# A change to a kernel

A Trainium2 kernel in raw Bass. Each change is traced through the code before it is run; then its result is given, and at the end why.

## The inputs

From the reference program:

~~~python
D_MODEL = 1024
BATCH = 1
SEQ = 256
DEPTH = 1
HEAD_DIM = 64
Q_BLOCK = 128
RMS_EPS = 1e-6
NEG_INF = -1e30
FORCE_SCORE = 1e9
N_BUCKETS = 32
BUCKET_EXACT = 16
BUCKET_MAX_DIST = 2048
A_HEADS = 4
A_CMP_LEN = 32
A_CMP_STRIDE = 16
A_PHI_HIDDEN = 128
A_SEL_BLOCK = 64
A_SEL_TOPK = 16
A_WINDOW = 512
B_GROUPS = ((128, 1), (512, 4), (2048, 16))
B_HEADS_PER_GROUP = 2
B_HEADS = B_HEADS_PER_GROUP * len(B_GROUPS)
C_HEADS = 4
D_HEADS = 4
D_Q_LORA = 256
D_KV_LORA = 128
D_NOPE = 64
D_ROPE = 32
D_VDIM = 64
ROPE_THETA = 10000.0
D_FF = 2816
FFN_CONV_WIDTH = 3
N_BRANCHES = 4
IN_SPLITS = (
    A_HEADS * HEAD_DIM,
    6 * HEAD_DIM,
    3 * A_HEADS,
    3 * B_HEADS * HEAD_DIM,
    3 * C_HEADS * HEAD_DIM,
    C_HEADS,
    D_Q_LORA,
    D_KV_LORA,
    D_ROPE,
)
D_IN = sum(IN_SPLITS)
A_OUT = A_HEADS * HEAD_DIM
B_OUT = B_HEADS_PER_GROUP * HEAD_DIM
C_OUT = C_HEADS * HEAD_DIM
D_OUT = D_HEADS * D_VDIM
DEPTH_2 = 2
CHUNK = 64
N_MEM = 256
EPS = 1e-6
IDX_HEADS = 8
def setup_inputs(seed=0):
    out = dict(first_inputs(seed))
    for name, value in second_inputs(seed + 1).items():
        if name != "x":
            out[name + "_2"] = value
    return out
def setup_inputs(seed=0):
    import zlib
    import numpy as np
    out = dict(_drawn_inputs(seed))
    spreads = {}
    factors = {'mla_q_norm': 3.219,
     'l0_ffn1_norm_2': 7.658,
     'l0_mix_norm_2': 3.895,
     'l0_a_q_norm_2': 8.0,
     'l0_a_k_norm_2': 8.0,
     'l0_idx_k_norm_2': 6.261,
     'l0_b_q_norm_2': 8.0,
     'l0_b_k_norm_2': 8.0,
     'l0_b_lq1_2': 8.0,
     'l0_b_lk1_2': 8.0,
     'l0_b_lq2_2': 21.416,
     'l0_b_subln_2': 8.0,
     'l0_mem_norm_2': 8.0,
     'l0_mem_src_norm_2': 8.0,
     'l0_mem_q_norm_2': 8.0,
     'l0_mem_k_norm_2': 8.0,
     'l0_ffn2_norm_2': 8.0,
     'l1_ffn1_norm_2': 8.0,
     'l1_mix_norm_2': 8.0,
     'l1_c_q_norm_2': 8.0,
     'l1_c_k_norm_2': 8.0,
     'l1_c_rel_bias_2': 4.272,
     'l1_mem_norm_2': 8.0,
     'l1_mem_src_norm_2': 8.0,
     'l1_mem_q_norm_2': 8.0,
     'l1_mem_k_norm_2': 8.0,
     'l1_ffn2_norm_2': 32.293,
     'l0_b_lk2_2': 8.0}
    for name, (base, spread) in spreads.items():
        noise = np.random.default_rng([zlib.crc32(name.encode()), seed]).standard_normal(out[name].shape)
        drawn = base * np.exp(spread * noise) if base else spread * noise
        out[name] = jnp.asarray(drawn.astype(out[name].dtype))
    for name, factor in factors.items():
        out[name] = (out[name] * factor).astype(out[name].dtype)
    return out
~~~

## The kernel

This version passes the check below. Parts that the changes do not touch are left out, as marked.

~~~python
import math
import numpy as np
import concourse.bass as bass
from concourse import mybir
F32 = mybir.dt.float32
F32R = mybir.dt.float32r
ACT = mybir.ActivationFunctionType
ALU = mybir.AluOpType
AX = mybir.AxisListType
P = 128
S = 256
NB = S // P
D = 1024
KT = D // P
DH = 64
# ... lines 16 to 20 left out
HALF = 512
# ... lines 22 to 39 left out
        self.at, self.n = {}, 0
# ... lines 41 to 48 left out
PARAM = Columns(mla_q=2, mla_kv=1, a_q=1, a_k=1, idx_k=1, b_q=1, b_k=1, subln=1, c_q=1, c_k=1,
# ... lines 50 to 86 left out
        self.first, self.count, self.width = first, count, width
        self.per = SLOT // width
        self.slots = -(-count // self.per)
# ... lines 90 to 102 left out
def first_in_columns():
    h64 = lambda base, i: list(range(base + 64 * i, base + 64 * i + 64))
    a_q, kv, b, c = 0, 256, 652, 1804
    tiles = []
# ... lines 107 to 109 left out
    for base in (b, b + 384):
        for t in range(3):
            tiles += h64(base, 2 * t) + h64(base, 2 * t + 1)
    for base in (c, c + 256):
        for t in range(2):
            tiles += h64(base, 2 * t) + h64(base, 2 * t + 1)
    rows = (h64(kv, 3) + h64(kv, 5) + list(range(640, 652)) + list(range(b + 768, b + 1152))
            + list(range(c + 512, c + 768)) + list(range(2572, 2576)) + list(range(2576, 2992)))
    return tiles, rows
def even_in_columns():
    r = lambda a, n: list(range(a, a + n))
    main = r(0, 512) + r(512, 512) + r(1536, 512) + r(2120, 512) + r(2632, 512) + r(1024, 512) + r(3144, 512)
    return main, r(2048, 64) * 2 + r(2112, 8)
# ... lines 123 to 129 stand in the diff
        if layer == 0:
# ... lines 131 to 137 stand in the diff
        out[name] = Matrix(first, count, width)
        first += out[name].slots
    return out, first
def pack_stream(x):
    plan, slots = stream_plan()
# ... lines 143 to 147 left out
    tiles, rows = first_in_columns()
# ... lines 149 to 159 left out
    for layer in range(2):
# ... lines 161 to 177 left out
        for i, piece in enumerate(pieces[name]):
# ... lines 179 to 181 left out
def pack_params(x):
# ... lines 183 to 191 left out
    for layer in range(2):
# ... lines 193 to 197 left out
    pos = x["nsa_cmp_pos"][0].T
# ... lines 199 to 206 left out
def pack_rows(x):
    first = [x[n][0] for n in ("norm_attn_pre", "norm_ffn_pre", "norm_attn_post", "norm_ffn_post")]
# ... lines 209 to 214 left out
NAMES = ["squares_ready", "sums_ready", "means_ready", "roots_ready", "rows_scaled", "tiles_turned",
         "turned_by_act", "turned_by_dve", "highs_ready", "banks_filled", "drained_by_act", "drained_by_dve",
# ... lines 217 to 227 left out
class Core:
    def __init__(self, nc, stream):
        self.nc = nc
        self.plan, self.slots = stream_plan()
# ... lines 232 to 242 left out
        self.xh = t("xh", [P, KT, S], F32R)
        self.xl = t("xl", [P, KT, S], F32R)
# ... lines 245 to 255 left out
        xn = self.xn_at = self.top
        self.xn = t("xn", [P, NB, D])
# ... lines 258 to 266 left out
        self.gain = t("gain", [P, 2, D])
# ... lines 268 to 271 left out
        self.param = t("param", [P, PARAM.n])
# ... lines 273 to 277 left out
        self.ident = CONST(self.const, "ident")
        self.products = self.u[:, 1, 2600:3368].rearrange("p (b g h d) -> p b g h d", b=NB, g=3, h=2)
        self.bank = [nc.alloc_psum_tensor(f"bank{i}", [P, HALF], F32) for i in range(8)]
        sem = nc.alloc_semaphore
        self.slot_loaded = [sem(f"slot_loaded{i}") for i in range(RING)]
        self.high_split, self.low_split, self.slot_used = sem("high_split"), sem("low_split"), sem("slot_used")
# ... lines 284 to 294 left out
    def over(self, name, shape, dtype, at):
        return self.nc.alloc_sbuf_tensor_at(name, shape, dtype, offset=at)
    def split_high(self, act, last):
        for n in range(self.act_next, min(last + LEAD, self.slots - 1) + 1):
            act.wait_ge(self.slot_loaded[n % RING], 16 * (n // RING + 1))
            act.activation(self.high[:, n % RING, :], self.raw[:, n % RING, :], ACT.Copy).then_inc(self.high_split, 1)
            self.act_next = n + 1
    def split_low(self, dve, last):
        for n in range(self.dve_next, min(last + LEAD, self.slots - 1) + 1):
            dve.wait_ge(self.high_split, n + 1)
            if n in self.unsplit:
                dve.drain().then_inc(self.low_split, 1)
                self.dve_next = n + 1
                continue
            dve.tensor_tensor(self.low[:, n % RING, :], self.raw[:, n % RING, :],
                              self.high[:, n % RING, :].bitcast(F32), ALU.subtract).then_inc(self.low_split, 1)
            self.dve_next = n + 1
    def piece(self, pe, m, i, width=None):
        if i % m.per == 0:
            pe.wait_ge(self.low_split, m.slot(i) + 1)
        at, r = m.offset(i), m.slot(i) % RING
        cut = slice(at, at + (width or m.width))
        return self.high[:, r, cut], self.low[:, r, cut]
    def release(self, instruction, m, i):
        if m.ends_slot(i):
            instruction.then_inc(self.slot_used, 1)
    def finish_output(self, instruction, m, i, s):
        instruction.then_inc(self.slot_used if m.ends_slot(i) else s["banks_filled"], 1)
    def wait_output(self, engine, m, i, s, others):
        if m.ends_slot(i):
            engine.wait_ge(self.slot_used, m.slot(i) + 1)
        else:
            engine.wait_ge(s["banks_filled"], others)
def mm3(pe, out, left, right, start, stop):
    (lh, ll), (rh, rl) = left, right
    pe.matmul(out, lh, rh, start=start, stop=False)
    pe.matmul(out, lh, rl, start=False, stop=False)
    return pe.matmul(out, ll, rh, start=False, stop=stop)
def mm(pe, out, left, right, start, stop):
    return pe.matmul(out, left, right, start=start, stop=stop)
class Stage:
    def __init__(self, core):
        self.core = core
    def tensor(self, pe, s):
        pass
    def scalar(self, act, s):
        pass
# ... lines 342 to 345 left out
class Setup(Stage):
# ... lines 347 to 354 left out
    def tensor(self, pe, s):
        c = self.core
        pe.wait_ge(c.first_loaded, 16 * len(self.loads()))
        mm(pe, c.bank[0][0:10, 0:TOE], PARAM(c.param, "rel")[0:32], TABLE(self.table, "hot_rel")[0:32],
# ... lines 359 to 366 stand in the diff
        dve.tensor_copy(c.small_rows[0:12, 1, :], c.bank[1][0:12, 0:TOE]).then_inc(s["out_taken"], 1)
class Loads:
    def __init__(self, *pairs):
        self.pairs = pairs
    def start(self, core, pool):
        for dst, src in self.pairs:
# ... lines 373 to 381 left out
class Turn(Stage):
    def __init__(self, core, batches, base=0):
        super().__init__(core)
        self.base, self.batches = base, []
        cols = seg = group = 0
        for batch in batches:
            segments, groups = batch or ((), ())
            first = cols
# ... lines 390 to 404 left out
    def bank(self, g):
        return self.core.bank[self.base + g % 4]
    def turn_rows(self, pe, s, n):
        for g, need, sources, width, kind, dst, gain in self.batches[n][1]:
# ... lines 409 to 421 left out
        for i, src, factor, at in segments:
# ... lines 423 to 431 left out
        for g, need, sources, width, kind, dst, gain in self.batches[n][1]:
# ... lines 433 to 442 left out
    def scale_rows(self, dve, s, n, step):
        c = self.core
        segments, _, cols = self.batches[n]
        for i, src, factor, at in segments:
# ... lines 447 to 449 left out
            dve.tensor_reduce(c.stat[:, at], sq, AX.X, ALU.add).then_inc(s["sums_ready"], 1)
        if segments:
            dve.wait_ge(s["sums_ready"], segments[-1][0] + 1)
        for i, src, factor, at in segments:
# ... lines 454 to 460 left out
        for i, src, factor, at in segments:
# ... lines 462 to 468 left out
        for g, need, sources, width, kind, dst, gain in self.batches[n][1]:
# ... lines 470 to 488 left out
    def scalar(self, act, s):
        for n in range(len(self.batches)):
            self.square_rows(act, s, n)
            self.copy_high(act, s, n)
    def vector(self, dve, s):
        step = Steps(dve, s["dve_step"])
        for n in range(len(self.batches)):
            self.scale_rows(dve, s, n, step)
# ... lines 497 to 514 stand in the diff
        c = self.core
        pe.wait_ge(s["low_turned"], self.tiles)
        pe.wait_ge(s["wide_ready"], 1)
        for b in range(NB):
            last = pe.transpose(c.bank[7][:, b * P:(b + 1) * P], c.inv_wide[:, b, :], c.ident)
        last.then_inc(s["wide_turned"], 1)
# ... lines 521 to 531 stand in the diff
            act.activation(c.xn[:, b, :], self.rows[:, b, :], ACT.Square, accum_out=c.inv[:, b:b + 1])\
               .then_inc(s["norm_squares"], 1)
        act.wait_ge(s["norm_means"], 1)
        act.activation(c.inv[:, 0:2], c.inv[:, 0:2], ACT.Sqrt).then_inc(s["norm_roots"], 1)
# ... lines 536 to 542 stand in the diff
            else:
                i = dve.scalar_tensor_tensor(low, self.bank(k), self.gain[:, k:k + 1], high, ALU.mult, ALU.subtract)
            i.then_inc(s["low_turned"], 1)
        if not self.norm:
            return
        dve.wait_ge(s["norm_squares"], NB)
        dve.tensor_scalar(c.inv[:, 0:2], c.inv[:, 0:2], 1.0 / D, EPS, ALU.mult, ALU.add).then_inc(s["norm_means"], 1)
# ... lines 550 to 561 left out
class ProjectTurned(Stage):
# ... lines 563 to 565 left out
        self.m, self.tiles, self.source, self.loads = core.plan[name], tiles, source, loads
        self.last = [(t + 1) * KT - 1 for t in range(tiles)]
        self.others = [sum(not self.m.ends_slot(i) for i in self.last[:t + 1]) for t in range(tiles)]
    def gpsimd(self, pool, s):
        c = self.core
        for rows, n, heads in (("rel_rows", 0, 10), ("t5_rows", 1, 12)):
            pool.dma_start(self.dram[rows], c.small_rows[0:heads, n, :]).then_inc(c.bounced, 16)
# ... lines 573 to 575 left out
    def tensor(self, pe, s):
        c = self.core
        self.source.tensor(pe, s)
        for t in range(self.tiles):
            if t == 2:
                self.source.row(pe, s)
            if t >= 4:
# ... lines 583 to 589 stand in the diff
            c.finish_output(last, self.m, i, s)
    def scalar(self, act, s):
        self.source.scalar(act, s)
        self.core.split_high(act, self.m.slot(self.last[-1]))
    def vector(self, dve, s):
        c = self.core
        self.source.vector(dve, s, row=True)
# ... lines 597 to 603 left out
class Project(Stage):
    def __init__(self, core, x, jobs, loads=None, source=None, scale=False, batches=None):
        super().__init__(core)
        self.source, self.scale = source, scale
# ... lines 608 to 618 left out
    def tensor(self, pe, s):
        c = self.core
        xh, xl = self.x
        if self.source:
            self.source.tensor(pe, s)
        for n, (m, i0, kts, width, dst) in enumerate(self.jobs):
            if n >= 2:
# ... lines 626 to 632 stand in the diff
                    last = mm3(pe, c.bank[2 * (n % 2) + b][:, 0:width], (xh[:, k, cut], xl[:, k, cut]), w,
                               j == 0, j == len(kts) - 1)
                if j == len(kts) - 1:
# ... lines 636 to 644 left out
    def scalar(self, act, s):
        c = self.core
        if self.source:
            self.source.scalar(act, s)
            act.wait_ge(s["inverse_ready"], 1)
        for n, (m, i0, kts, width, dst) in enumerate(self.jobs):
            c.split_high(act, m.slot(i0 + len(kts) - 1))
            c.wait_output(act, m, i0 + len(kts) - 1, s, self.others[n])
            act.activation(dst[0], c.bank[2 * (n % 2)][:, 0:width], ACT.Copy,
                           scale=c.inv[:, 2:3] if self.scale else 1.0).then_inc(s["drained_by_act"], 1)
            if self.turn.batches[n][0]:
                self.rows_there(act, s, n)
                self.turn.square_rows(act, s, n)
            if n:
                self.turn.copy_high(act, s, n - 1)
        self.turn.copy_high(act, s, len(self.jobs) - 1)
    def vector(self, dve, s):
        c = self.core
        step = Steps(dve, s["dve_step"])
        if self.source:
            self.source.vector(dve, s)
        for n, (m, i0, kts, width, dst) in enumerate(self.jobs):
# ... lines 667 to 680 left out
class Residual(Stage):
    def __init__(self, core, name, x, kts, factor=1.0, gain=None, loads=None, source=None):
        super().__init__(core)
        self.source = source
        self.m, self.x, self.kts, self.factor, self.gain, self.loads = core.plan[name], x, kts, factor, gain, loads
# ... lines 686 to 689 left out
    def tensor(self, pe, s):
        c, m = self.core, self.m
        xh, xl = self.x
        if self.source:
            self.source.tensor(pe, s)
        for k in range(self.kts):
            self.input_wait(pe, s, k)
            for half in range(2):
                i = 2 * k + half
                w = c.piece(pe, m, i)
                for b in range(NB):
                    cut = slice(b * P, (b + 1) * P)
                    last = mm3(pe, c.bank[4 + 2 * b + half][:, :], (xh[:, k, cut], xl[:, k, cut]), w,
                               k == 0, k == self.kts - 1)
                c.release(last, m, i)
    def row_factor(self, b):
# ... lines 706 to 712 stand in the diff
            self.source.scalar(act, s)
        c.split_high(act, self.m.slot(self.m.count - 1))
        if self.gain is None:
            return
        act.wait_ge(c.slot_used, self.m.slot(self.m.count - 1) + 1)
        for b in range(NB):
            for half in range(2):
                act.activation(c.square[:, b, half * HALF:(half + 1) * HALF], c.bank[4 + 2 * b + half][:, :], ACT.Square,
                               accum_out=c.stat[:, 2 * b + half:2 * b + half + 1]).then_inc(s["squares_ready"], 1)
        act.wait_ge(s["means_ready"], 1)
        act.activation(c.stat[:, 4:6], c.stat[:, 4:6], ACT.Sqrt).then_inc(s["roots_ready"], 1)
    def vector(self, dve, s):
# ... lines 725 to 728 left out
        step = Steps(dve, s["sum_step"])
        dve.wait_ge(c.slot_used, self.m.slot(self.m.count - 1) + 1)
# ... lines 731 to 738 left out
        for b in range(NB):
            for half in range(2):
                ps = c.bank[4 + 2 * b + half][:, :]
                cut = slice(half * HALF, (half + 1) * HALF)
# ... lines 743 to 748 left out
class Ffn(Residual):
    def __init__(self, core, up, down, source, factor=1.0, gain=None, conv=False, loads=None):
        super().__init__(core, down, (core.hh, core.hl), FT, factor, gain, loads)
        self.up, self.conv, self.rows = core.plan[up], conv, source
        work = core.square[:, :, :].rearrange("p a b -> p (a b)")
        part = lambda at, n, w: work[:, at:at + n * w].rearrange("p (n w) -> p n w", n=n)
# ... lines 755 to 760 left out
    def tensor(self, pe, s):
        c = self.core
        self.rows.tensor(pe, s)
        for f in range(FT):
            if f == 1:
                self.rows.row(pe, s)
            if f >= 4:
                pe.wait_ge(s["partial_ready" if self.conv else "gates_ready"], f - 3)
# ... lines 769 to 775 stand in the diff
                    c.release(last, self.up, i)
        super().tensor(pe, s)
    def input_wait(self, pe, s, k):
        pe.wait_ge(s["hidden_ready"], k + 1)
    def scalar(self, act, s):
        c = self.core
        self.rows.scalar(act, s)
        w = PARAM(c.param, "conv_w").rearrange("p (j f) -> p j f", j=3)
        bias = PARAM(c.param, "conv_b")
        late = 1 if self.conv else 0
        c.split_high(act, self.up.first)
        for step in range(FT + 1 + late):
            if step < FT:
                c.split_high(act, self.up.first + step + 1)
            if step < FT and self.conv:
                f = step
                act.wait_ge(s["partial_ready"], f + 1)
                if f >= 3:
                    act.wait_ge(s["gates_ready"], f - 2)
                for part, col in ((0, f), (1, FT + f)):
                    last = act.activation(self.mixed[:, f % 3, part * S:(part + 1) * S],
                                          self.scaled_in[:, f % 2, part * S:(part + 1) * S], ACT.Identity,
                                          bias=bias[:, col:col + 1], scale=w[:, 2, col:col + 1])
                last.then_inc(s["scores_ready"], 1)
            if 0 <= step - late < FT:
                f = step - late
                act.wait_ge(s["convolved"], f + 1)
                gate = self.mixed[:, f % 3, 0:S] if self.conv else self.silu[:, f % 3, :]
                act.activation(gate, gate, ACT.Silu).then_inc(s["inputs_ready"], 1)
            if 0 <= step - late - 1 < FT:
                f = step - late - 1
                act.wait_ge(s["gates_ready"], f + 1)
                act.activation(c.hh[:, f, :], self.product[:, f % 2, :], ACT.Copy).then_inc(s["highs_ready"], 1)
        Residual.scalar(self, act, s)
    def vector(self, dve, s):
        c = self.core
        self.rows.vector(dve, s, self.factor, row=True)
# ... lines 813 to 816 left out
        for step in range(FT + 2 + late):
            if step < FT:
                f = step
                dve.wait_ge(c.slot_used, self.up.first + f + 1)
# ... lines 821 to 823 left out
                if self.conv:
                    if f >= 2:
                        dve.wait_ge(s["scores_ready"], f - 1)
                        dve.wait_ge(s["convolved"], f - 1)
# ... lines 828 to 831 left out
                else:
                    if f >= 3:
                        dve.wait_ge(s["gates_ready"], f - 2)
                    dve.tensor_tensor(self.silu[:, f % 3, :], ps[:, 0:S], row, ALU.mult).then_inc(s["convolved"], 1)
            if self.conv and 0 <= step - 1 < FT:
                f = step - 1
                dve.wait_ge(s["scores_ready"], f + 1)
                for j in (1, 0):
                    back = 2 - j
                    for part, col in ((0, f), (1, FT + f)):
                        if j == 0:
                            dve.wait_ge(s["dve_step"], 2 * f + 1 + part)
# ... lines 844 to 849 left out
                i.then_inc(s["convolved"], 1)
            if 0 <= step - late - 1 < FT:
                f = step - late - 1
                dve.wait_ge(s["inputs_ready"], f + 1)
                if f >= 2:
                    dve.wait_ge(s["hidden_ready"], f - 1)
                gate = self.mixed[:, f % 3, 0:S] if self.conv else self.silu[:, f % 3, :]
                value = self.mixed[:, f % 3, S:HALF] if self.conv else c.bank[f % 4][:, S:HALF]
                dve.tensor_tensor(self.product[:, f % 2, :], gate, value, ALU.mult).then_inc(s["gates_ready"], 1)
            if 0 <= step - late - 2 < FT:
                f = step - late - 2
                dve.wait_ge(s["highs_ready"], f + 1)
# ... lines 862 to 866 left out
class Merge(Stage):
    TILES = ((0, 1), (2,), (3, 4), (5, 6))
    def tensor(self, pe, s):
        c = self.core
# ... lines 871 to 876 stand in the diff
                for j, k in enumerate(kts):
                    i = half * len(kts) + j
                    w = c.piece(pe, branch, i)
                    for b in range(NB):
                        cut = slice(b * P, (b + 1) * P)
# ... lines 882 to 902 stand in the diff
                    if n:
                        act.wait_ge(s["out_taken"], 4 * (n - 1) + q + 1)
                    act.activation(c.square[:, q // 2, (q % 2) * HALF:(q % 2 + 1) * HALF], c.bank[q][:, :],
                                   ACT.Sigmoid, scale=c.inv[:, 2 + b:3 + b]).then_inc(s["gates_ready"], 1)
    def vector(self, dve, s):
        c = self.core
        step = Steps(dve, s["dve_step"])
        for n in range(4):
# ... lines 911 to 916 stand in the diff
                    g = c.square[:, q // 2, (q % 2) * HALF:(q % 2 + 1) * HALF]
                    out = c.xn[:, b, half * HALF:(half + 1) * HALF]
                    if n == 0:
                        dve.tensor_tensor(out, g, c.bank[4 + q][:, :], ALU.mult).then_inc(s["out_taken"], 1)
                    else:
                        dve.wait_ge(s["out_taken"], 4 * n + q)
                        step(dve.tensor_tensor(c.square[:, 2, 0:HALF], g, c.bank[4 + q][:, :], ALU.mult))
                        dve.tensor_tensor(out, out, c.square[:, 2, 0:HALF], ALU.add).then_inc(s["out_taken"], 1)
class Unit:
    def __init__(self, q, k, v, parts, scale, dv, finish, cols, bias=None, minus=False, extra=None):
        self.q, self.k, self.v, self.parts, self.scale, self.dv = q, k, v, parts, scale, dv
        self.finish, self.cols, self.bias, self.minus, self.extra = finish, cols, bias, minus, extra
        self.n, self.nk = len(q), sum(parts)
class Attention(Stage):
    def __init__(self, core, units, before=None, loads=None):
        super().__init__(core)
        self.units, self.before, self.loads = units, before, loads
# ... lines 934 to 940 left out
        bank = self.core.bank[self.SCORE_BANKS[i % 3]]
# ... lines 942 to 983 left out
    def scalar(self, act, s):
        c, units = self.core, self.units
        c.split_high(act, -LEAD)
        def exp(i):
            u = units[i]
            act.wait_ge(s["logits_ready"], i + 1)
            if i >= 4:
                act.wait_ge(s["probs_turned"], i - 3)
            for j in range(u.n):
                dst = c.prob[:, i % 4, j, 0:u.nk]
                src, scale = (dst, 1.0) if u.bias is not None else (self.scores(i)[:, j, :], u.scale)
                col = u.cols.start + j * (u.cols.step or 1)
                last = act.activation(dst, src, ACT.Exp, bias=c.nmax[:, col:col + 1],
                                      scale=scale, accum_out=c.den[:, col:col + 1])
            last.then_inc(s["probs_ready"], 1)
        exp(0)
        for i, u in enumerate(units):
            if i + 1 < len(units):
                exp(i + 1)
            act.wait_ge(s["probs_turned"], i + 1)
            if i >= 2:
                act.wait_ge(s["out_ready"], i - 1)
            size, tiles = u.parts[0], u.n * len(u.parts)
            act.activation(c.prob_t[0:size, i % 2, 0:tiles, :],
                           c.bank[2 + i % 2][0:size, 0:tiles * P].rearrange("p (n q) -> p n q", q=P),
                           ACT.Copy).then_inc(s["probs_copied"], 1)
    def vector(self, dve, s):
        c, units = self.core, self.units
        step = Steps(dve, s["dve_step"])
# ... lines 1013 to 1042 left out
def scaled(core, dst, factor=None, add=False):
    def finish(dve, step, u, ps):
# ... lines 1045 to 1050 left out
        for j in range(u.n):
            col = u.cols.start + j * (u.cols.step or 1)
            last = dve.scalar_tensor_tensor(dst[:, j, :], ps[:, j, :], core.rden[:, col:col + 1], dst[:, j, :],
# ... lines 1054 to 1058 left out
class Compress(Stage):
    def __init__(self, core):
        super().__init__(core)
# ... lines 1062 to 1070 stand in the diff
        self.lf = free[:, 560:568].rearrange("p (b h) -> p b h", b=NB)
        self.t1 = free[:, 576:584].rearrange("p (b h) -> p b h", b=NB)
        self.t2 = free[:, 592:600].rearrange("p (b h) -> p b h", b=NB)
        self.cq = free[:, 608:616].rearrange("p (b h) -> p b h", b=NB)
# ... lines 1075 to 1077 left out
    def tensor(self, pe, s):
        c = self.core
        pe.wait_ge(s["inputs_ready"], 1)
# ... lines 1081 to 1089 stand in the diff
        mm(pe, c.bank[2][:, 0:4], upto, self.lf[:, 0, :], True, True)
        mm(pe, c.bank[2][:, 4:8], ones, self.lf[:, 0, :], True, False)
        mm(pe, c.bank[2][:, 4:8], upto, self.lf[:, 1, :], False, True).then_inc(s["scores_ready"], 1)
        for h in range(4):
            ps = c.bank[3 + h // 2][:, (h % 2) * S:(h % 2 + 1) * S]
            mm(pe, ps[:, 0:P], self.spread[:, 0, h, :], upto, True, True)
            mm(pe, ps[:, P:S], self.spread[:, 0, h, :], ones, True, False)
            last = mm(pe, ps[:, P:S], self.spread[:, 1, h, :], upto, False, True)
        last.then_inc(s["scores_ready"], 1)
        pe.wait_ge(s["gates_ready"], 1)
        mm(pe, c.bank[5][:, 0:16], PARAM(c.param, "w2k"), self.g[:, 0, :], True, True)
# ... lines 1101 to 1108 stand in the diff
        step(act.activation(self.t2, self.t1, ACT.Abs))
        step(act.activation(self.t2, self.t2, ACT.Exp, scale=-1.0))
        act.activation(self.t2, self.t2, ACT.Ln, bias=1.0).then_inc(s["means_ready"], 1)
        for b in range(NB):
# ... lines 1113 to 1134 stand in the diff
        last.then_inc(s["sums_ready"], 1)
        c.split_low(dve, self.m.first + self.m.slots - 1)
        dve.wait_ge(s["means_ready"], 1)
        step(dve.scalar_tensor_tensor(self.lf, self.t1, 0.0, self.t2, ALU.min, ALU.subtract))
        dve.tensor_copy(self.spread, self.lf.unsqueeze(3).to_broadcast([P, NB, 4, P]))\
# ... lines 1140 to 1163 left out
        step = Steps(dve, s["dve_step"])
# ... lines 1165 to 1183 left out
class Dilated(Stage):
    def __init__(self, core, kept_products, base):
        super().__init__(core)
        c = core
        cut = slice(base, base + 12)
# ... lines 1189 to 1195 left out
    def scalar(self, act, s):
        act.wait_ge(s["inputs_ready"], 1)
        for b in range(NB):
            last = act.activation(self.e[:, b], self.e[:, b], ACT.Exp)
        last.then_inc(s["probs_ready"], 1)
    def vector(self, dve, s):
        step = Steps(dve, s["dve_step"])
# ... lines 1203 to 1205 left out
        for g in range(3):
            last = dve.tensor_tensor(e[:, :, g], m, nm[:, :, g], ALU.subtract)
        last.then_inc(s["inputs_ready"], 1)
# ... lines 1209 to 1215 left out
        for g in range(3):
            last = dve.tensor_tensor(e[:, :, g], e[:, :, g], total, ALU.mult)
        step(last)
        for b in range(NB):
            x = self.products[:, b].rearrange("p g h d -> p (g h) d")
            w = e[:, b].rearrange("p g h -> p (g h)").unsqueeze(2).to_broadcast([P, 6, DH])
            last = dve.tensor_tensor(self.t[:, b].rearrange("p g h d -> p (g h) d"), x, w, ALU.mult)
# ... lines 1223 to 1247 left out
    def scalar(self, act, s):
        c = self.core
        for i, (b, pair) in enumerate(self.units):
            nk = (b + 1) * P
            act.wait_ge(s["scores_ready"], i + 1)
            if i >= 2:
                act.wait_ge(s["out_taken"], i - 1)
            ps = c.bank[i % 2][:, :].rearrange("p (j k) -> p j k", j=2)[:, :, 0:nk]
            act.activation(self.relu[:, i % 2, :, 0:nk], ps, ACT.Relu, scale=DH ** -0.5)\
               .then_inc(s["probs_ready"], 1)
    def vector(self, dve, s):
        c = self.core
        step = Steps(dve, s["dve_step"])
# ... lines 1261 to 1283 left out
class Lambda(Stage):
    def vector(self, dve, s):
        c = self.core
        step = Steps(dve, s["dve_step"])
# ... lines 1288 to 1290 left out
        dve.tensor_reduce(c.small[:, 144:146], c.square[:, 0, 0:2 * DH].rearrange("p (n d) -> p n d", n=2),
                          AX.X, ALU.add).then_inc(s["sums_ready"], 1)
# ... lines 1293 to 1297 left out
    def scalar(self, act, s):
        c = self.core
        act.wait_ge(s["sums_ready"], 1)
        act.activation(c.small[:, 146:148], c.small[:, 144:146], ACT.Exp).then_inc(s["probs_ready"], 1)
# ... lines 1302 to 1313 left out
def half(tile, h, cols=slice(None)):
# ... lines 1315 to 1317 left out
def first_units(c, compress):
# ... lines 1319 to 1321 left out
    for b in range(NB):
        nk, parts = (b + 1) * P, [P] * (b + 1)
        keys, qs = slice(0, nk), block_cut(b)
        for pair in pairs:
            q = [half(c.t, h, qs) for h in pair]
            rows = slice((pair[0] % 2) * DH, (pair[0] % 2 + 1) * DH)
# ... lines 1328 to 1340 left out
    base = 2 * len(units)
    for b in range(NB):
        nk, parts = (b + 1) * P, [P] * (b + 1)
        keys, qs = slice(0, nk), block_cut(b)
        for heads in ((0, 2), (1, 3), (4,), (5,)):
# ... lines 1346 to 1348 left out
            cut = slice(heads[0], heads[-1] + 1, 2)
# ... lines 1350 to 1353 left out
    at = base + 12
    for b in range(NB):
        nk, parts = (b + 1) * P, [P] * (b + 1)
        keys, qs = slice(0, nk), block_cut(b)
# ... lines 1358 to 1374 left out
def head_batch(c, at, width, t0, gain, head=DH):
    segments, groups = [], []
    for b in range(NB):
        rows = c.u[:, b, at:at + width]
        if gain:
            segments.append((rows.rearrange("p (h d) -> p h d", d=head), 1.0))
        groups += turn_groups(rows, width // P, c.t, PARAM(c.param, gain) if gain else None, len(segments), t0, block_cut(b))
    return segments, groups
def turn_groups(rows, tiles, dst, gain, need, t0, cut):
    return [(need, [rows[:, (q + j) * P:(q + j + 1) * P] for j in range(min(4, tiles - q))], P, "f32",
             dst[:, t0 + q:t0 + min(q + 4, tiles), cut], gain) for q in range(0, tiles, 4)]
def memory_stages(c, layer):
    u, t, heads = c.u, c.t, 4
# ... lines 1388 to 1399 stand in the diff
            at = 2 * len(units)
            dst = c.o[:, b, 0:HALF].rearrange("p (h d) -> p h d", h=heads)[:, pair[0]:pair[0] + 2, :]
            v = [[u[:, k, HALF + h * P:HALF + (h + 1) * P] for k in range(NB)] for h in pair]
            units.append(Unit([t[:, 4 + h, block_cut(b)] for h in pair], [t[:, h, :] for h in pair], v, [P, P],
                              P ** -0.5, P, scaled(c, dst), slice(at, at + 2)))
# ... lines 1405 to 1408 left out
def out_turn(c, tiles, gain=None, segments=()):
    groups = []
    for b in range(NB):
        for q in range(0, tiles, 4):
            n = min(4, tiles - q)
            cut = (slice(None), slice(q, q + n), block_cut(b))
# ... lines 1415 to 1420 left out
def first_mixer(c, dram):
# ... lines 1422 to 1430 left out
    for b in range(NB):
        q, kv = u[:, b, 784:1040], u[:, b, 1040:1168]
        segments += [(q.unsqueeze(1), 1.0), (kv.unsqueeze(1), 1.0)]
        for tile, rows, g in ((0, q[:, 0:P], "mla_q"), (1, q[:, P:2 * P], "mla_q"), (2, kv, "mla_kv")):
            col = PARAM(c.param, g)[:, tile % 2:tile % 2 + 1]
            cut = (slice(None), slice(tile, tile + 1), block_cut(b))
# ... lines 1437 to 1446 left out
        for n, at in enumerate((1200, 2096)):
# ... lines 1448 to 1450 left out
    units, base = first_units(c, compress)
# ... lines 1452 to 1455 left out
def even_mixer(c, dram):
# ... lines 1457 to 1460 left out
    batches = [head_batch(c, 3584, P, 12, "idx_k"), head_batch(c, 0, HALF, 0, "a_q"), head_batch(c, HALF, HALF, 4, "a_k"),
# ... lines 1462 to 1468 left out
    for b in range(NB):
        nk, parts = (b + 1) * P, [P] * (b + 1)
        keys, qs = slice(0, nk), block_cut(b)
# ... lines 1472 to 1478 left out
        for pair in ((0, 1), (2, 3)):
            for part in range(2):
                at, heads = 2 * len(units), slice(pair[0], pair[0] + 2)
                rows = slice(part * DH, (part + 1) * DH)
# ... lines 1483 to 1491 left out
def odd_mixer(c, dram):
    x, u, t, m = (c.xh, c.xl), c.u, c.t, c.plan["odd"]
    batches = [head_batch(c, n * HALF, HALF, 4 * n, "c_q" if n < 2 else "c_k") for n in range(4)] + [None, None]
    st = [Project(c, x, [(m, n * KT, range(KT), HALF, [u[:, b, n * HALF:(n + 1) * HALF] for b in range(NB)])
                         for n in range(6)], source=Source(c, c.h, x, gain="l1_mix", norm=True), scale=True,
                  batches=batches), MaskBand(c)]
    units = []
    for b in range(NB):
        nk, parts = (b + 1) * P, [P] * (b + 1)
        keys, qs = slice(0, nk), block_cut(b)
# ... lines 1502 to 1514 left out
    rows = lambda gain: Source(c, c.h, x, gain=gain, norm=True)
# ... lines 1516 to 1519 left out
    for layer in range(2):
# ... lines 1521 to 1530 left out
        after = [(c.bias[:, 0:16, :], toeplitz(dram["band_wide"], 16))] if layer == 0 else []
# ... lines 1532 to 1535 left out
def program(nc, dram, out):
    core = Core(nc, dram["stream"])
# ... lines 1538 to 1545 left out
    with nc.Block() as block:
# ... lines 1547 to 1570 left out
        def _(sp):
            for dst, src in stages[0].loads():
                sp.dma_start(dst, src).then_inc(core.first_loaded, 16)
            for n in range(core.act_next):
                if n >= RING:
                    sp.wait_ge(core.slot_used, n - RING + 1)
# ... lines 1577 to 1596 left out
~~~

## The check

Each version is built for the chip and then run in the instruction-level simulator with its race detector on. The run must end, and the outputs must be finite and agree with the reference within bounds. A version can fail by a data race, a semaphore race, a deadlock, NaN or inf, wrong values, a read of memory that it has not written, or a refusal by the build. The simulator fills memory that was never written with NaN and refuses most reads of bytes that still belong to an earlier tile.

## Change 1, to the kernel above

~~~diff
--- before.py
+++ after.py
@@ -123,7 +123,7 @@
 def stream_plan():
     plan = [("in_t", 15 * KT, P), ("in_n", 3 * KT, HALF), ("mla", 3, HALF), ("phi", 32, P)]
     for i in range(4):
-        plan += [(f"branch{i}", 2 if i == 1 else 4, HALF), (f"gate{i}", 2 * KT, HALF)]
+        plan += [(f"gate{i}", 2 * KT, HALF), (f"branch{i}", 2 if i == 1 else 4, HALF)]
     plan += [("w_o", 2 * KT, HALF), ("up", FT * 2 * KT, P), ("down", 2 * FT, HALF)]
     for layer in range(2):
         plan += [(f"up1_{layer}", FT * 2 * KT, P), (f"down1_{layer}", 2 * FT, HALF)]
@@ -131,7 +131,7 @@
             plan += [("even_tail", KT, S), ("even", 7 * KT, HALF), ("even_out", 2 * KT, HALF)]
         else:
             plan += [("odd", 6 * KT, HALF), ("odd_out", 2 * KT, HALF)]
-        plan += [(f"wkv{layer}", 2 * KT, HALF), (f"wq{layer}", KT, HALF), (f"wo{layer}", 8, HALF)]
+        plan += [(f"wq{layer}", KT, HALF), (f"wkv{layer}", 2 * KT, HALF), (f"wo{layer}", 8, HALF)]
         plan += [(f"up2_{layer}", FT * 2 * KT, P), (f"down2_{layer}", 2 * FT, HALF)]
     out, first = {}, 0
     for name, count, width in plan:
@@ -359,8 +359,11 @@
            True, True).then_inc(s["out_ready"], 1)
         mm(pe, c.bank[1][0:12, 0:TOE], PARAM(c.param, "t5")[0:32], TABLE(self.table, "hot_t5")[0:32],
            True, True).then_inc(s["out_ready"], 1)
+    def scalar(self, act, s):
+        self.core.split_high(act, 0)
     def vector(self, dve, s):
         c = self.core
+        c.split_low(dve, 0)
         dve.wait_ge(s["out_ready"], 2)
         dve.tensor_tensor(c.small_rows[0:10, 0, :], c.bank[0][0:10, 0:TOE], TABLE(self.table, "rel_mask")[0:10],
                           ALU.add).then_inc(s["out_taken"], 1)
@@ -497,18 +500,24 @@
             self.copy_low(dve, s, n)
 class Source:
     def __init__(self, core, rows, dst, tiles=KT, gain=None, norm=False, base=4):
-        self.core, self.rows, self.dst, self.tiles, self.norm, self.base = core, rows, dst, tiles, norm, base
+        self.core, self.rows, self.dst, self.tiles, self.norm = core, rows, dst, tiles, norm
+        self.banks = (4, 5, 6, 7, 2, 3) if base == 4 else (0, 1, 2, 3)
         n = ROWS.index(gain) * KT if gain else None
         self.gain = PARAM(core.param, "gains")[:, n:n + KT] if gain else None
     def bank(self, k):
-        return self.core.bank[self.base + k // 2][:, (k % 2) * S:(k % 2 + 1) * S]
+        return self.core.bank[self.banks[k % len(self.banks)]][:, 0:S]
+    def turn_tile(self, pe, s, k):
+        for b in range(NB):
+            last = pe.transpose(self.bank(k)[:, b * P:(b + 1) * P], self.rows[:, b, k * P:(k + 1) * P],
+                                self.core.ident)
+        last.then_inc(s["rows_turned"], 1)
     def tensor(self, pe, s):
-        for k in range(self.tiles):
-            for b in range(NB):
-                last = pe.transpose(self.bank(k)[:, b * P:(b + 1) * P], self.rows[:, b, k * P:(k + 1) * P],
-                                    self.core.ident)
-            if k % 2 == 1:
-                last.then_inc(s["rows_turned"], 1)
+        for k in range(min(self.tiles, len(self.banks))):
+            self.turn_tile(pe, s, k)
+    def arrive(self, pe, s, k):
+        pe.wait_ge(s["low_turned"], k + 1)
+        if k + len(self.banks) < self.tiles:
+            self.turn_tile(pe, s, k + len(self.banks))
     def row(self, pe, s):
         if not self.norm:
             return
@@ -521,11 +530,9 @@
     def scalar(self, act, s):
         c = self.core
         for k in range(self.tiles):
-            act.wait_ge(s["rows_turned"], k // 2 + 1)
+            act.wait_ge(s["rows_turned"], k + 1)
             scale = 1.0 if self.gain is None else self.gain[:, k:k + 1]
-            i = act.activation(self.dst[0][:, k, :], self.bank(k), ACT.Copy, scale=scale)
-            if k % 2 == 1:
-                i.then_inc(s["high_turned"], 1)
+            act.activation(self.dst[0][:, k, :], self.bank(k), ACT.Copy, scale=scale).then_inc(s["high_turned"], 1)
         if not self.norm:
             return
         for b in range(NB):
@@ -536,7 +543,7 @@
     def vector(self, dve, s, factor=1.0, row=False):
         c = self.core
         for k in range(self.tiles):
-            dve.wait_ge(s["high_turned"], k // 2 + 1)
+            dve.wait_ge(s["high_turned"], k + 1)
             high, low = self.dst[0][:, k, :].bitcast(F32), self.dst[1][:, k, :]
             if self.gain is None:
                 i = dve.tensor_tensor(low, self.bank(k), high, ALU.subtract)
@@ -583,7 +590,7 @@
                 pe.wait_ge(s["drained_by_dve"], t - 3)
             for k in range(KT):
                 if t == 0:
-                    pe.wait_ge(s["low_turned"], k + 1)
+                    self.source.arrive(pe, s, k)
                 i = t * KT + k
                 last = mm3(pe, c.bank[t % 4][:, 0:S], c.piece(pe, self.m, i), (c.xh[:, k, :], c.xl[:, k, :]),
                            k == 0, k == KT - 1)
@@ -626,7 +633,7 @@
                 self.rows_there(pe, s, n - 2)
             for j, k in enumerate(kts):
                 if self.source and n == 0:
-                    pe.wait_ge(s["low_turned"], k + 1)
+                    self.source.arrive(pe, s, k)
                 w = c.piece(pe, m, i0 + j, width)
                 for b in range(NB):
                     cut = slice(b * P, (b + 1) * P)
@@ -706,7 +713,7 @@
         return self.factor
     def input_wait(self, pe, s, k):
         if self.source:
-            pe.wait_ge(s["low_turned"], k + 1)
+            self.source.arrive(pe, s, k)
     def scalar(self, act, s):
         c = self.core
         if self.source:
@@ -769,7 +776,7 @@
             for part in range(2):
                 for k in range(KT):
                     if f == 0 and part == 0:
-                        pe.wait_ge(s["low_turned"], k + 1)
+                        self.rows.arrive(pe, s, k)
                     i = (2 * f + part) * KT + k
                     last = mm3(pe, c.bank[f % 4][:, part * S:(part + 1) * S], c.piece(pe, self.up, i),
                                (c.xh[:, k, :], c.xl[:, k, :]), k == 0, k == KT - 1)
@@ -871,6 +878,17 @@
         for n in range(4):
             branch, gate = c.plan[f"branch{n}"], c.plan[f"gate{n}"]
             kts = self.TILES[n]
+            for half in range(2):
+                if n:
+                    pe.wait_ge(s["gates_ready"], 4 * (n - 1) + 2 * half + 2)
+                for k in range(KT):
+                    i = half * KT + k
+                    w = c.piece(pe, gate, i)
+                    for b in range(NB):
+                        cut = slice(b * P, (b + 1) * P)
+                        last = mm3(pe, c.bank[2 * half + b][:, :], (c.xh[:, k, cut], c.xl[:, k, cut]), w,
+                                   k == 0, k == KT - 1)
+                    c.release(last, gate, i)
             if n:
                 pe.wait_ge(s["out_taken"], 4 * n)
             for half in range(2):
@@ -882,21 +900,14 @@
                         last = mm3(pe, c.bank[4 + 2 * half + b][:, :], (c.oh[:, k, cut], c.ol[:, k, cut]), w,
                                    j == 0, j == len(kts) - 1)
                     c.release(last, branch, i)
-            for half in range(2):
-                for k in range(KT):
-                    i = half * KT + k
-                    w = c.piece(pe, gate, i)
-                    for b in range(NB):
-                        cut = slice(b * P, (b + 1) * P)
-                        last = mm3(pe, c.bank[2 * half + b][:, :], (c.xh[:, k, cut], c.xl[:, k, cut]), w,
-                                   k == 0, k == KT - 1)
-                    c.release(last, gate, i)
     def scalar(self, act, s):
         c = self.core
         for n in range(4):
             gate = c.plan[f"gate{n}"]
             for half in range(2):
                 c.split_high(act, gate.first + 2 * half + 1)
+                if half:
+                    c.split_high(act, gate.first + gate.slots)
                 act.wait_ge(c.slot_used, gate.first + 2 * half + 2)
                 for b in range(NB):
                     q = 2 * half + b
@@ -911,6 +922,9 @@
             gate = c.plan[f"gate{n}"]
             for half in range(2):
                 c.split_low(dve, gate.first + 2 * half + 1)
+                if half == 0:
+                    c.split_low(dve, gate.first + gate.slots)
+                    dve.wait_ge(c.slot_used, gate.first + gate.slots + 1)
                 for b in range(NB):
                     q = 2 * half + b
                     dve.wait_ge(s["gates_ready"], 4 * n + q + 1)
@@ -1062,9 +1076,7 @@
         c = core
         self.m = c.plan["phi"]
         free = c.u[:, 0, 2600:3720]
-        self.x = free[:, 0:512].rearrange("p (l c) -> p l c", c=16)
-        self.xh = c.over("blocks_h", [P, 32, 16], F32R, c.xn_at)
-        self.xl = c.over("blocks_l", [P, 32, 16], F32R, c.xn_at + 512 * 4)
+        self.x = c.xn[:, 1, :].rearrange("p (l c) -> p l c", c=32)
         self.g = free[:, 512:544].rearrange("p (a c) -> p a c", a=2)
         self.v = core.small[:, 0:DH]
         self.k = core.small[:, DH:DH + 16]
@@ -1081,9 +1093,7 @@
         for l in range(32):
             c.piece(pe, self.m, l)
             w = c.raw[:, self.m.slot(l) % RING, self.m.offset(l):self.m.offset(l) + P]
-            for part, rows in ((0, slice(0, DH)), (1, slice(DH, P))):
-                last = mm(pe, c.bank[part][:, 0:16], w[rows], self.x[rows, l, :],
-                           l == 0, l == 31)
+            last = mm(pe, c.bank[0][:, 0:32], w, self.x[:, l, :], l == 0, l == 31)
             c.release(last, self.m, l)
         pe.wait_ge(s["partial_ready"], 1)
         upto, ones = CONST(c.const, "upto"), CONST(c.const, "ones")
@@ -1101,8 +1111,6 @@
         mm(pe, c.bank[6][0:16, 0:DH], self.g[:, 1, :], PARAM(c.param, "w2v"), True, True).then_inc(s["out_ready"], 1)
     def scalar(self, act, s):
         c = self.core
-        act.wait_ge(s["convolved"], 1)
-        act.activation(self.xh[:, :, :], self.x, ACT.Copy).then_inc(s["highs_ready"], 1)
         c.split_high(act, self.m.first + self.m.slots - 1)
         step = Steps(act, s["act_step"])
         act.wait_ge(s["sums_ready"], 1)
@@ -1113,22 +1121,20 @@
             last = act.activation(self.gates[:, b, :], c.u[:, b, 128:140], ACT.Sigmoid)
         last.then_inc(s["roots_ready"], 1)
         act.wait_ge(c.slot_used, self.m.first + self.m.slots)
-        act.activation(self.g[:, 0, :], c.bank[0][:, 0:16], ACT.Gelu_apprx_tanh)
-        act.activation(self.g[:, 1, :], c.bank[1][:, 0:16], ACT.Gelu_apprx_tanh).then_inc(s["gates_ready"], 1)
+        act.activation(self.g, c.bank[0][:, 0:32].rearrange("p (a c) -> p a c", a=2), ACT.Gelu_apprx_tanh)\
+           .then_inc(s["gates_ready"], 1)
     def vector(self, dve, s):
         c = self.core
         step = Steps(dve, s["dve_step"])
-        step(dve.memset(self.x[:, :, 15:16], 0.0))
-        tok = c.t[:, 4, :].rearrange("p (c l) -> p l c", l=16)
-        pos = PARAM(c.param, "cmp_pos")
-        for part in range(2):
-            cut = slice(16 * part, 16 * part + 16)
-            last = dve.tensor_tensor(self.x[:, cut, 0:15], tok[:, :, part:part + 15],
-                                     pos[:, cut].unsqueeze(2).to_broadcast([P, 16, 15]), ALU.add)
-        last.then_inc(s["convolved"], 1)
-        dve.wait_ge(s["highs_ready"], 1)
-        dve.tensor_tensor(self.xl[:, :, :], self.x, self.xh[:, :, :].bitcast(F32), ALU.subtract)\
-           .then_inc(s["inputs_ready"], 1)
+        step(dve.memset(c.xn[:, 1, :], 0.0))
+        for rows, at in ((slice(0, DH), 0), (slice(DH, P), 16)):
+            tok = c.t[rows, 4, :].rearrange("p (c l) -> p l c", l=16)
+            pos = PARAM(c.param, "cmp_pos")[rows]
+            for part in range(2):
+                cut = slice(16 * part, 16 * part + 16)
+                last = dve.tensor_tensor(self.x[rows, cut, at:at + 15], tok[:, :, part:part + 15],
+                                         pos[:, cut].unsqueeze(2).to_broadcast([DH, 16, 15]), ALU.add)
+        last.then_inc(s["inputs_ready"], 1)
         bias = PARAM(c.param, "f_bias")
         for b in range(NB):
             last = dve.tensor_tensor(self.t1[:, b, :], c.u[:, b, 780:784], bias, ALU.add)
@@ -1388,12 +1394,13 @@
     wkv, wq, wo = c.plan[f"wkv{layer}"], c.plan[f"wq{layer}"], c.plan[f"wo{layer}"]
     mem = c.u[:, :, 2048:3072]
     x = (c.xh, c.xl)
-    out = [Project(c, x, [(wkv, n * KT, range(KT), HALF, [u[:, b, n * HALF:(n + 1) * HALF] for b in range(NB)])
+    keys, queries = head_batch(c, 0, HALF, 0, f"mk{layer}", P), head_batch(c, D, HALF, 4, f"mq{layer}", P)
+    both = (keys[0] + queries[0], keys[1] + [(g[0] + NB, *g[1:]) for g in queries[1]])
+    out = [Project(c, x, [(wq, 0, range(KT), HALF, [u[:, b, D:D + HALF] for b in range(NB)])],
+                   source=Source(c, c.h, x, gain=f"l{layer}_mem", norm=True), scale=True),
+           Project(c, x, [(wkv, n * KT, range(KT), HALF, [u[:, b, n * HALF:(n + 1) * HALF] for b in range(NB)])
                           for n in range(2)], source=Source(c, mem, x, gain=f"l{layer}_src", norm=True), scale=True,
-                   batches=[head_batch(c, 0, HALF, 0, f"mk{layer}", P), None]),
-           Project(c, x, [(wq, 0, range(KT), HALF, [u[:, b, D:D + HALF] for b in range(NB)])],
-                   source=Source(c, c.h, x, gain=f"l{layer}_mem", norm=True), scale=True,
-                   batches=[head_batch(c, D, HALF, 4, f"mq{layer}", P)])]
+                   batches=[both, None])]
     units = []
     for b in range(NB):
         for pair in ((0, 1), (2, 3)):
~~~

### Trace

1. The hunks in order.
   - `stream_plan`: gate before branch, wq before wkv.
   - Setup: `split_high(act, 0)` and `split_low(dve, 0)` added.
   - Source: one tile per bank, banks (4,5,6,7,2,3) or (0,1,2,3). `rows_turned` and `high_turned` now count per tile, and `arrive` issues later transposes.
   - ProjectTurned, Project, Residual, Ffn: `arrive` replaces the `low_turned` wait.
   - Merge: gates first on the tensor queue; extra splits and a `slot_used` wait.
   - Compress: `x` moves to `c.xn[:, 1, :]` with 32 columns, one K=128 matmul into bank 0, `convolved` and `highs_ready` removed.
   - memory_stages: wq Project first, then wkv with a joined batch.

2. Slot geometry. One Merge half is 8 pieces of 512 and uses two slots, so `per` is 4 and SLOT is 2048. A gate is 4 slots and each branch is one (branch1 half filled). With gate first, the branch slot is `gate.first + gate.slots`. Consumption is gate then branch, and wq, wkv, wo, so both match the new plan. `pack_stream` is partly hidden, but `pieces[name]` goes by name.

3. Source counts. With base 4 and 8 tiles, `tensor` issues k=0..5 on banks 4,5,6,7,2,3. `arrive(0)` waits `low_turned` 1 and turns tile 6 into bank 4; `arrive(1)` turns tile 7 into bank 5; `arrive(2)` onward only waits. ScalarE waits `rows_turned` k+1 and VectorE waits `high_turned` k+1, so `low_turned` k+1 means both readers of the bank are done. Reuse is ordered by `pe.wait_ge(s["low_turned"], k + 1)`.

4. Do banks 2 and 3 collide with the consumer? Project job 0 fills banks 0 and 1, and job 1 fills 2 and 3 only after job 0 has passed `arrive(7)`, where its `kts` is `range(KT)`, as in odd and in both memory stages. Ffn f=0 uses bank 0, f=1 bank 1 and f=2 bank 2, the last two after `arrive(7)`. ProjectTurned t=2 likewise. `row` writes bank 7 behind `low_turned` 8. None of these overlaps a live tile.

5. Can `arrive` deadlock? ScalarE stays in `source.scalar` until `rows_turned` 8, before its own `split_high`. TensorE issues tile 7 at `arrive(1)`, after the k=0 matmul, whose `piece` waits `low_split` for the first slot. That slot must therefore be split by an earlier stage, which was not needed before. For in_t, Setup now splits slots 0..LEAD, closing that case. SP loads run over `range(core.act_next)` and start without ScalarE. For Ffn, the preceding Residual calls `split_high` on its last slot, which reaches LEAD further. For wkv, the wq Project does the same. The low split of those stages is on hidden lines, but each already had to feed `piece` through the same `split_low` with its built-in LEAD.

6. Residual with a base-0 source of 8 tiles is harder. Tile 7 is issued at `arrive(3)`, after k=0,1,2, that is pieces 0..5, slots 0 and 1. Both must be split ahead, so LEAD has to be at least 2. LEAD is in the left-out lines, and which Residuals carry an 8-tile Source is also left out. With 4 tiles nothing extra is issued. Merge's last split is branch3's slot plus LEAD, so w_o gets slots 0..LEAD-1. This remains open: LEAD of 1 with such a Source would hang.

7. Merge by hand. At n=0, TensorE fills banks 0..3 and then, without an `out_taken` wait, banks 4..7. VectorE half 0 splits low through first+4+LEAD, needing highs that ScalarE issues in half 1. ScalarE half 0 waits `slot_used` first+2, which needs only lows first and first+1, already issued. Its sigmoids then run and half 1 splits on. Loading slot first+4+LEAD needs use through first+4+LEAD-RING, which is at most first+3 when RING exceeds LEAD; those gate slots do not wait on VectorE's sums of this n. No cycle.

8. Merge n=1. Gate half 0 waits `gates_ready` 2, so the sigmoids have read banks 0 and 1; half 1 waits 4. ScalarE rewrites `square` behind `out_taken` q+1. Branch waits `out_taken` 4 before banks 4..7. VectorE waits `slot_used` first+5, branch included, before reading bank 4+q. At n=3 the same holds with the `gates_ready` and `out_taken` counts 8 higher. Ordered throughout.

9. Compress values. `x` is 32x32 floats, exactly the 1024 of `xn[:, 1, :]`. Memset clears everything and `step` orders the following writes. Rows 0..63 fill columns 0..14, and rows 64..127 fill 16..30; the rest is zero. So `w.T @ x` gives w[0:64] results in columns 0..15 and w[64:128] results in 16..31, matching the old banks 0 and 1. The Gelu view (a c) puts them in `g[:, 0]` and `g[:, 1]`. VectorE operands in the second trip all start at partition 64, one quadrant, so the Trainium skill's quadrant hang does not arise. `inputs_ready` rides on the last VectorE write; VectorE is strict FIFO by the Trainium skill, and TensorE waits on it. The dropped copies `xh` and `xl` fed no printed matmul.

10. Is `xn[:, 1, :]` free? The old scratch lay in `xn[:, 0, :]`, 2 x 2048 bytes. Printed writers of `xn` are Source's squares and Merge's sums, in other stages. `self.spread` has 1024 floats, is written by VectorE while TensorE may still read `x`, and its place is in left-out lines. If it sat in row 1 the two would race; in row 0 it would have been legal before, since the old copies were dead by then. The printed lines show no conflict, but do not exclude one.

11. Memory batch. Keys give NB=2 segments, queries two more; query groups' needs become 3 and 4 through `g[0] + NB`. Four groups use four banks by g % 4. `t` tiles 0..3 and 4..7 match the Units. Queries at u 1024..1535 come from the previous stage; `mem` at 2048 is untouched by wq. Batch-less Project: `batch or ((), ())` accepts None per job, while the default for `batches=None` is hidden. Statistic columns total 16, as for one odd batch.

12. Weighing. No certain fault is visible. The remaining risks are a hang if LEAD is 1 with an 8-tile base-0 Source, and a race if `spread` shares row 1 of `xn`. The riskiest new access is the late transpose into a reused bank, closed by `pe.wait_ge(s["low_turned"], k + 1)`; the added Setup split supplies the first slot it depends on. The forecast is a pass, with a hang as the chief alternative.

Verdict before the run: it passes the check (chance of passing: 71 in 100).

### Result

The version passed the check.

## Why change 1 passed

A near version deadlocked:

~~~text
DeadlockException: Deadlock detected!
simulate(): machine quiescent with 61 timeline(s) still parked — deadlock:
  core 0 I-107: parked on SemWait { wait: SyncWait { sync_type: semaphore, id: 105, ant_name: Some("low_split"), wait_mode: sem_ge_imm, wait_value: Some(1), wait_reg: None }, receive_overhead_ns: 29 }
  core 0 I-11195: parked on SemWait { wait: SyncWait { sync_type: semaphore, id: 177, ant_name: Some("rows_turned_odd"), wait_mode: sem_ge_imm, wait_value: Some(8), wait_reg: None }, receive_overhead_ns: 8 }
[cut]
~~~

From that version to this one:

~~~diff
--- before.py
+++ after.py
@@ -360,6 +360,9 @@
         mm(pe, c.bank[1][0:12, 0:TOE], PARAM(c.param, "t5")[0:32], TABLE(self.table, "hot_t5")[0:32],
            True, True).then_inc(s["out_ready"], 1)
+    def scalar(self, act, s):
+        self.core.split_high(act, 0)
     def vector(self, dve, s):
         c = self.core
+        c.split_low(dve, 0)
         dve.wait_ge(s["out_ready"], 2)
         dve.tensor_tensor(c.small_rows[0:10, 0, :], c.bank[0][0:10, 0:TOE], TABLE(self.table, "rel_mask")[0:10],
~~~

The easiest place to break is the first projection. `arrive` now issues late transposes from inside the matmul loop: tile 6 at k=0, tile 7 at k=1. Between them stands the k=0 matmul, whose `piece` runs `pe.wait_ge(self.low_split, m.slot(i) + 1)`, a wait for 1 on the first slot. ScalarE meanwhile goes through `act.wait_ge(s["rows_turned"], k + 1)` up to 8 before its own `split_high`. Without an earlier split, TensorE waits for slot 0, VectorE's low split waits for ScalarE's high split, and ScalarE waits for tile 7, which TensorE has not issued.

The near version's message shows both ends: I-107 parked on `low_split` at 1, and I-11195 parked on `rows_turned_odd` at 8. The message does not name the engines; TensorE and ScalarE are the likely ones, from the code.

The lines that differ are Setup's `self.core.split_high(act, 0)` and `c.split_low(dve, 0)`. They split slot 0 and LEAD more before the projection begins, and neither waits on a transpose. With `in_t` pieces 128 wide, 16 fit in a slot, so k=0 needs only slot 0. The rule comes from the code: a wait placed before an engine's remaining work must be met without that work.

On a chip. No chip run of this version is shown, and a pass in the simulator leaves that open.

The trace in hindsight. The forecast was right. Step 5 decided it: it found that the first slot "must therefore be split by an earlier stage" and that Setup supplies it for `in_t`, which is what the near version's message confirms. Step 6 left a hang open if LEAD were 1 with an 8-tile base-0 Source, and step 10 left a race open if `spread` shared row 1 of `xn`; both rested on left-out lines. The pass shows that neither hang nor race occurs in the simulated run, but it does not reveal LEAD or where `spread` lies. Step 5 also left the low splits of later stages to hidden lines; the run shows they do not hang.

To carry over. When a change moves producer work, here late transposes, behind a consumer's wait for a weight slot, check that the slot's splits are issued before any engine in that chain waits for the moved work, above all in the first stage, which has no predecessor splitting ahead.
